# A change to a kernel

A Trainium2 kernel in raw Bass. Each change is traced through the code before it is run; then its result is given, and at the end why.

## The inputs

From the reference program:

~~~python
D_MODEL = 1024
BATCH = 1
SEQ = 512
DEPTH = 1
HEAD_DIM = 64
A_HEADS = 6
A_BRANCHES = ((128, 1), (512, 4), (2048, 16))
B_HEADS = 4
B_KEY_DIM = 32
B_VAL_DIM = 64
B_GATE_RANK = 16
B_GATE_TAU = 16.0
B_CHUNK = 16
C_HEADS = 6
C_BLOCK = 256
C_TOPK = 3
C_QCHUNK = 16
REL_BUCKETS = 32
REL_MAX_DIST = 2048
D_FF = 4 * D_MODEL
EPS = 1e-6
NEG_INF = -1e30
A_WIDTH = A_HEADS * HEAD_DIM
B_QK = B_HEADS * B_KEY_DIM
B_WIDTH = B_HEADS * B_VAL_DIM
C_WIDTH = C_HEADS * HEAD_DIM
MIX_WIDTH = A_WIDTH + B_WIDTH + C_WIDTH
IN_SIZES = (A_WIDTH, A_WIDTH, A_WIDTH, B_QK, B_QK, B_WIDTH, B_WIDTH, B_GATE_RANK, C_WIDTH, C_WIDTH, C_WIDTH)
IN_WIDTH = sum(IN_SIZES)
DEPTH_2 = 2
GRID_W = 64
CTX_LEN = 256
MLA_HEADS = 8
QK_NOPE = 64
QK_ROPE = 32
V_HEAD = 64
Q_LORA = 384
KV_LORA = 256
AXIS_ROPE = QK_ROPE // 2
ROPE_BASE = 10000.0
Q_BLOCK = 128
FNET_GROUPS = 4
FNET_GROUP_W = 64
FNET_W = FNET_GROUPS * FNET_GROUP_W
HYENA_W = 256
HYENA_CONV = 3
FILTER_EMB = 33
FILTER_ORDER = 64
OFF_Q = 0
def setup_inputs(seed=0):
    out = dict(first_inputs(seed))
    for name, value in second_inputs(seed + 1).items():
        if name != "x":
            out[name + "_2"] = value
    return out
def setup_inputs(seed=0):
    import zlib
    import numpy as np
    out = dict(_drawn_inputs(seed))
    spreads = {}
    factors = {'norm1_w': 3.53,
     'gla_b_a': 3.81,
     'gla_norm_w': 8.0,
     'norm2_w': 3.112,
     'final_norm_w': 2.7,
     'ctx_2': 4.752,
     'norm1_g_2': 3.416,
     'q_norm_g_2': 8.0,
     'kv_norm_g_2': 8.0,
     'hy_conv_b_2': 8.0,
     'hy_b1_2': 7.602,
     'hy_freq_2': 8.0,
     'hy_b2_2': 5.654,
     'norm2_g_2': 4.334}
    for name, (base, spread) in spreads.items():
        noise = np.random.default_rng([zlib.crc32(name.encode()), seed]).standard_normal(out[name].shape)
        drawn = base * np.exp(spread * noise) if base else spread * noise
        out[name] = __import__('jax').numpy.asarray(drawn.astype(out[name].dtype))
    for name, factor in factors.items():
        out[name] = (out[name] * factor).astype(out[name].dtype)
    return out
~~~

## The kernel

This version passes the check below. Parts that the changes do not touch are left out, as marked.

~~~python
import math
from contextlib import ExitStack
import numpy as np
import concourse.bass as bass
from concourse import mybir
F32 = mybir.dt.float32
F32R = mybir.dt.float32r
ALU = mybir.AluOpType
ACT = mybir.ActivationFunctionType
AX = mybir.AxisListType
P = 128
D = 1024
KT = D // P
S = 512
SC = 256
T2 = S + SC
DH = 64
EPS = 1e-6
A_HEADS = 6
B_HEADS, B_DK, B_DV, B_RANK, B_CHUNK, B_TAU = 4, 32, 64, 16, 16, 16.0
C_HEADS = 6
NCHUNK = S // B_CHUNK
REL_BUCKETS, REL_MAX = 32, 2048
# ... lines 24 to 26 left out
NOPE, ROPE = 64, 32
QL, KVL = 384, 256
HY = 256
SLOT = 1024
RING = 5
SPLIT_RING = 4
AHEAD = 2
GROUP = 4
NGROUP = 32 // GROUP
# ... lines 36 to 65 left out
    which = j // 16 * 8 + j % 8
    c["rope"] = np.tile(np.cos(ang)[:, which].T, (P // ROPE, 1))
# ... lines 68 to 75 left out
CONSTS = ["ident", "row", "spread", "mean64", "in_chunk", "not_first", "bucket_of", "log_reach", "rope", "rope_sin", "sign", "dft64"]
CONST_W = {"ident": P, "row": 11, "spread": P, "mean64": P, "in_chunk": P // B_CHUNK, "not_first": S,
# ... lines 78 to 92 left out
        step = 4 if L == S else 2
# ... lines 94 to 104 left out
        lo, hi = math.log(1e-2) / 1.5, math.log(1e-2) / 0.3
# ... lines 106 to 114 left out
    flat, at = [], {}
    for k, rows in out.items():
        at[k] = (len(flat), len(rows), rows[0].shape[1])
# ... lines 118 to 122 left out
def vec_plan():
    plan, at = {}, 0
# ... lines 125 to 129 left out
        at += n
# ... lines 131 to 137 stand in the diff
        self.sems, self.counts, self.at = {}, {}, {}
    def sem(self, name):
# ... lines 140 to 142 left out
    def did(self, name, key):
        name, part = PART_OF.get(name, (name, None))
        key = key if part is None else (part, key)
        assert (name, key) not in self.at, (name, key)
        self.counts[name] = self.counts.get(name, 0) + 1
        self.at[name, key] = self.counts[name]
        return self.sem(name), 1
    def when(self, name, key):
        name, part = PART_OF.get(name, (name, None))
        key = key if part is None else (part, key)
        return self.sem(name), (self.known[name, key] if self.known else 1)
class Dmas:
    def __init__(self, sem):
        self.sem, self.total = sem, 0
    def did(self):
        self.total += 16
        return self.sem, 16
def build(nc, dr, out_t, plan, known):
    with ExitStack() as top:
        led = Ledger(nc, top, known)
        did, when = led.did, led.when
# ... lines 164 to 171 left out
        WS = keep("weight_split", [P, SPLIT_RING, 2, SLOT], F32R)
        squares_at = free_at[0]
        SQ = keep("squares", [P, 2, T2])
        SQF = keep("shifted", [P, T2])
        X = keep("residual", [P, KT, T2])
        C = {n: keep("c_" + n, [P, CONST_W[n]]) for n in CONSTS if n not in ("bucket_of", "log_reach", "rope_sin")}
        vecs = keep("vecs", [P, VECS])
        MOD = keep("modulation", [P, 2, 2, 48])
        GS = keep("gain_scale", [P, 2, 2, 2, KT])
        gain_12 = keep("gain_of_both_norms", [P, KT])
        rs = keep("row_stats", [P, 1])
        norms = keep("filter_norms", [P, 2, 2])
        small = {name: keep("s_" + name, [P, cols]) for name, cols in (
            ("rel_bias", A_HEADS + C_HEADS), ("w_a2", P), ("fw1", 128), ("fw2", 128), ("fw3", 1024))}
        small_rows = {"rel_bias": REL_BUCKETS, "w_a2": B_RANK, "fw1": 33, "fw2": 64, "fw3": 64}
        arena = free_at[0] + 127 & ~127
        def place(name, shape, offset, dtype=F32):
            assert arena + offset + 4 * int(np.prod(shape[1:])) <= nc.sbuf_usable_end, name
            return nc.alloc_sbuf_tensor_at(name, shape, dtype, offset=arena + offset)
# ... lines 191 to 217 left out
        act_tmp_1 = place("hidden_tmp_1", [P, 2, S], 65536)
        squares_2 = place("squares_with_gain", [P, 2, S], 69632)
# ... lines 220 to 222 left out
        LAT = place("latents", [P, 5, T2], 0)
        KR = place("k_rope", [P, T2], 15360)
# ... lines 225 to 232 stand in the diff
        FE = place("fourier_even", [P, 512], 59424)
        FA = place("fourier_mid", [P, T2 // P, 512], 61472)
        VH = place("v_heads", [P, 2, MH * 2 * DH], 73760, F32R)
        OC = place("spectrum_odd", [P, 2, 512], 18432)
# ... lines 237 to 255 left out
        psum = top.enter_context(nc.psum_tensor("psum", [P, 8, 512], F32))
        X1, XB = [(0, S)], [(0, S), (S, T2)]
# ... lines 258 to 262 left out
        def vec(name, i=0, rows=P):
            return vecs[0:rows, VEC[name][0] + i:VEC[name][0] + i + 1]
        def bank(b, w=512, n=1):
            if n == 1:
                return psum[:, b, 0:w]
            return psum[:, b:b + 2, :].rearrange("p b w -> p (b w)")[:, 0:w]
# ... lines 269 to 275 left out
        bank_of = {}
        loads, load_at, split_at, split_use, done_with, next_split = [], {}, {}, {}, {}, {}
        inputs_first, inputs_rest, inputs_strips = (Dmas(led.sem("inputs_" + n)) for n in ("first", "rest", "strips"))
        inputs_context, inputs_late = Dmas(led.sem("inputs_context")), Dmas(led.sem("inputs_late"))
# ... lines 280 to 295 left out
        def lo_of(j):
            return "split_lo_pool" if j % 3 == 2 else "split_lo_vec"
        FINAL = 3 * P
        def sum_rows(nt, c):
            return FU[0:nt, 0, 0:P] if c == FINAL else SQ[0:nt, 1, c:c + P]
# ... lines 301 to 357 left out
        def mix_1_lo(t):
            return "mix1_pool" if OUT_ORDER.index(t) % 2 else "mix1_vec", ("lo", t)
# ... lines 360 to 417 left out
        IN2 = [(9, "conv", 2), (11, "conv", 4), (10, "conv", 3), (12, "conv", 5), (13, "rope", 0), (0, "latent", 0), (1, "latent", 1),
               (2, "latent", 2), (3, "latent", 3), (4, "latent", 4), (5, "fourier", 0), (6, "fourier", 1), (7, "conv", 0), (8, "conv", 1)]
        def two_on(name, m):
            return load_at[name(m + AHEAD)] if m + AHEAD < KT else load_at[name(m)] + AHEAD
        def in2_span(l, i):
            _, kind, j = IN2[i]
            return XB if kind == "rope" or kind == "latent" and j > 2 else ranges_of(l)
# ... lines 425 to 443 left out
        def tensor_program(pe):
# ... lines 445 to 447 left out
            def take(n=1, pool=None):
                kind = pool or ("pair" if n == 2 else "one")
                banks = pools.get(kind) or ([0, 2, 4, 6] if n == 2 else list(range(8)))
                b = banks[next_bank[kind] % len(banks)]
                next_bank[kind] += 1
                if pool is None:
                    next_bank["one" if n == 2 else "pair"] = (b + n) % 8 if n == 2 else (b // 2 + 1) % 4
                return b
            def wait_bank(*banks):
                for b in banks:
                    for name, key in freed.pop(b, ()):
                        pe.wait_ge(*when(name, key))
            def use_load(name, index, width=SLOT, split=False):
                i = len(loads)
                load_at[name, index] = i
                if split:
                    split_at[i] = len(split_use)
                    split_use[split_at[i]] = None
                loads.append((name, index, width, split))
                return i
            def keep_busy(n):
                b = take()
# ... lines 470 to 477 stand in the diff
                    for n, (squares, name, key) in enumerate(planes):
                        if n and idle:
                            keep_busy(idle)
                        pe.wait_ge(*when(name, key))
                        for t in range(nt):
                            m = pe.matmul(psum[0:nt, b, c:c + P], C["row"][:, 5 - t:5 - t + nt], squares[:, t * P:(t + 1) * P],
                                          start=n + t == 0, stop=n == len(planes) - 1 and t == nt - 1)
                m.then_inc(*did(tag + "_pe", "sums"))
                freed[b] = [freed_by]
            def sums_and_last(tag, sums, last, lo, hi, c=0):
                return (hi - lo) // P, c, [(sums[:, lo:hi], tag + "_vec", ("sum", KT - 2)), (last[:, lo:hi], tag + "_act", ("square", KT - 1))]
            def on_all_partitions(tag, nt, what="spread", c=0, r0=0, n=None, b=None):
                if b is None:
                    b = take(n or 2)
                    wait_bank(*range(b, b + (n or 2)))
                bank_of[tag, what] = b
                pe.wait_ge(*when(tag + "_vec", ("inverse", c)))
                for t in range(nt):
                    m = pe.matmul(psum[:, b + r0 + t // 4, t % 4 * P:(t % 4 + 1) * P], C["ident"][0:nt, t:t + 1].broadcast_to([nt, P]), sum_rows(nt, c),
                                  start=True, stop=True)
                    if t % 4 == 3 or t == nt - 1:
                        m.then_inc(*did(tag + "_pe", (what, r0 + t // 4)))
                return b
# ... lines 501 to 540 left out
            def product(tag, tiles, x, ranges, x_ready, evac, pool=None, order=range(KT)):
# ... lines 542 to 550 left out
                for k in range(KT):
                    for (i, _), b, load in zip(tiles, bs, at):
                        j = split_at[load]
                        w = WS[:, j % SPLIT_RING, :, order[k] * P:(order[k] + 1) * P]
                        if k == 0:
                            pe.wait_ge(*when(lo_of(j), j))
# ... lines 557 to 563 stand in the diff
                            split_use[j] = (tag, i)
                            for r in range(len(ranges)):
# ... lines 566 to 778 left out
            def mixers():
# ... lines 780 to 820 left out
                for _ in out:
                    pass
# ... lines 823 to 828 stand in the diff
                                sums_at, spread_at = (1, 4) if len(ranges) > 1 else (2, 6)
                                pair_in_parts(tag + "_up", [(f, w1(f)) for f in fs], HS, norm_tag, up_evac, sums_at, spread_at)
# ... lines 831 to 834 left out
                    elif g > 0:
                        for m in range(0, KT, 2):
                            j = split_at[use_load(*w2(g - 1, m // 2), split=True)]
                            pe.wait_ge(*when(lo_of(j), j))
# ... lines 839 to 845 stand in the diff
                                        pe.wait_ge(*when(tag + "_vec", ("lo", f, last_up(ranges, f))))
                                    w = WS[:, j % SPLIT_RING, :, (i * GROUP + jj) * P:(i * GROUP + jj + 1) * P]
# ... lines 848 to 880 left out
            def block_1():
# ... lines 882 to 884 left out
                for i in range(2, PARTED):
# ... lines 886 to 900 stand in the diff
                for lo, hi, nm in streams_of(l):
                    L, tag = hi - lo, f"filt{l}{nm}"
                    nt = L // P
# ... lines 904 to 944 left out
            def in_projection_2(l, norm_tag):
# ... lines 946 to 949 left out
                next(filt)
# ... lines 951 to 958 stand in the diff
                        bank_of[tag, i] = b
                    at = [use_load(*w, split=True) for _, w in pair]
                    steps = product_as_made(tag, pair, HS_2, X1, lambda k: part_ready(norm_tag + "a", k), evac, bs, at)
# ... lines 962 to 966 left out
                for i in range(2, 14):
                    if l and i == 4:
# ... lines 969 to 975 stand in the diff
                    if i == 10:
                        b = on_all_partitions(f"qn{l}", hi_all // P)
# ... lines 978 to 982 left out
            def mid(l):
# ... lines 984 to 1086 left out
                def back(lo, hi, nm):
                    L = hi - lo
# ... lines 1089 to 1219 left out
                    yield from product_as_made(out, tiles, HS_T2, halves_of(l), lambda i: ((f"mix2_{l}_act", ("hi", i)), mix2_lo(l, i)),
                                               lambda m, r: (out + "_vec", ("add", m, last_piece(halves_of(l), r))), bs, at, MIX2)
# ... lines 1222 to 1259 left out
        def vector_program(ve):
# ... lines 1261 to 1273 left out
            def square_sum(tag, n, buf, tmp, a, z):
                if n == 0 or n == KT - 1 and tag in LAST_APART:
                    return
                ve.wait_ge(*when(tag + "_act", ("square", n)))
                if n > 1:
                    ve.wait_ge(*when(tag + "_vec", ("sum", n - 1)))
                ve.tensor_tensor(buf[:, 0, a:z], buf[:, 0, a:z], tmp[:, a:z], ALU.add).then_inc(*did(tag + "_vec", ("sum", n)))
# ... lines 1281 to 1287 left out
                ve.tensor_tensor(SQ[:, 0, a:z], SQ[:, 0, a:z], SQ[:, 1, a:z], ALU.add).then_inc(*did(square_tag(norm, n, p) + "_vec", ("sum", n)))
# ... lines 1289 to 1295 left out
            def inverse(tag, nt, c=0):
                x = sum_rows(nt, c)
                ve.wait_ge(*when(tag + "_act", ("root", c)))
                ve.reciprocal(x, x).then_inc(*did(tag + "_vec", ("inverse", c)))
# ... lines 1300 to 1306 stand in the diff
                            ve.wait_ge(*when(tag + "_pe", (what, r)))
# ... lines 1308 to 1313 left out
                for t in range(KT):
                    if t + 1 < KT:
                        scaled(t + 1)
                    if t % 2:
                        yield
# ... lines 1319 to 1325 stand in the diff
                            ve.scalar_tensor_tensor(out=lo, in0=tmp, scalar=shift(t, r), in1=hi.bitcast(F32), op0=ALU.add,
                                                    op1=ALU.subtract).then_inc(*did(tag + "_vec", ("lo", t, r)))
# ... lines 1328 to 1333 left out
                        ve.scalar_tensor_tensor(out=x[:, a:z], in0=x[:, a:z], scalar=gain(t), in1=bank(bank_of[tag, "spread"] + r, z - a),
                                                op0=ALU.mult, op1=ALU.mult).then_inc(*did(tag + "_vec", ("scaled", t, r)))
# ... lines 1336 to 1347 left out
            def modulation():
                yield
                for n in range(48):
                    yield
                    ve.wait_ge(mod_sem[n % 4], 16 * (n // 4 + 1))
                    if n == 0:
                        ve.wait_ge(mod_cond, 32)
                    for v in range(2):
                        if n + v:
                            ve.wait_ge(*when("mod_vec", ("dot", n - 1, 1) if v == 0 else ("dot", n, 0)))
                        ve.tensor_tensor_reduce(out=mod_scratch[:, :], in0=mod_ring[:, n % 4, :], in1=cond[:, v, :], scale=1.0, scalar=0.0, op0=ALU.mult,
                                                op1=ALU.add, accum_out=MOD[:, 0, v, n:n + 1]).then_inc(*did("mod_vec", ("dot", n, v)))
                b0 = VEC["bmod_0"][0]
                ve.wait_ge(*when("mod_vec", ("dot", 47, 1)))
                for v in range(2):
                    ve.tensor_tensor(MOD[:, 0, v, :], MOD[:, 0, v, :], vecs[:, b0:b0 + 48], ALU.add).then_inc(*did("mod_vec", ("bias", v)))
                    ve.wait_ge(*when("mod_vec", ("bias", v)))
                    for w in range(2):
                        gains(0, v, w)
# ... lines 1367 to 1632 left out
                                ve.tensor_tensor(x, ps, x, ALU.add).then_inc(*did(tag + "_vec", ("add", m, p)))
# ... lines 1634 to 1637 left out
            def mlp(tag, w1, w2, HS, G, act_tmp, ranges, gate, work, sums, gained=None, next_norm=None):
                hi = ranges[-1][1]
                for g in range(NGROUP + 1):
# ... lines 1641 to 1658 left out
                    elif g > 0:
                        for m in range(0, KT, 2):
                            stage(*w2(g - 1, m // 2))
                            for i in range(2):
                                for p, (r, a, z, c) in enumerate(pieces_of(ranges)):
# ... lines 1664 to 1667 left out
                                    x, ps = X[:, m + i, a:z], psum[:, bank_of[tag, "down", g - 1, m + i] + r, c:c + z - a]
                                    if gate is None:
                                        ve.tensor_tensor(x, ps, x, ALU.add).then_inc(*did(tag + "_vec", ("down", g - 1, m + i, p)))
# ... lines 1671 to 1680 stand in the diff
            def add_down(tag, m, p, norm, gate):
                g, (_, a, z) = NGROUP - 1, parts_of(norm)[p]
# ... lines 1683 to 1687 left out
            def second_down(gate, gain, shift):
# ... lines 1689 to 1701 left out
                split_lo(last + 3)
# ... lines 1703 to 1723 stand in the diff
                mixers()
                out_projection("out1", lambda m: ("w_out1", m), X1, "n2", None, HS_T1, lambda t, r: vec("norm2", t), None)
                mlp("mlp1", lambda f: ("w_ff1", f), lambda g, m: ("w_ff2", (g, m)), HS_T1, G1, act_tmp_1, X1, None, beside_mlp(), "n3", "n3g")
                between_blocks()
            def filters(l):
                yield
                saved = 0
                for si, (lo, hi, nm) in enumerate(streams_of(l)):
                    L, tag = hi - lo, f"filt{l}{nm}"
                    nt = L // P
                    def sine(which, dst, ps, bias_name):
                        d, n_ = dst[0:64, 0:L], fturns[0:64, 0:L]
                        ve.tensor_scalar(d, ps, vec(bias_name, 0, 64), vec(f"ffr_{l}", 0, 64), ALU.add, ALU.mult).then_inc(*did(tag + "_vec", ("sine", which)))
                        magic = 1.5 * 2 ** 23
                        ve.wait_ge(*when(tag + "_vec", ("sine", which)))
                        ve.tensor_scalar(n_, d, 1.0 / (2 * math.pi), magic, ALU.mult, ALU.add).then_inc(*did(tag + "_vec", ("turns", which)))
                        ve.wait_ge(*when(tag + "_vec", ("turns", which)))
                        ve.tensor_scalar(n_, n_, magic, None, ALU.subtract).then_inc(*did(tag + "_vec", ("whole", which)))
# ... lines 1742 to 1748 left out
                            ve.scalar_tensor_tensor(out=d, in0=n_, scalar=-c, in1=d, op0=ALU.mult, op1=ALU.add).then_inc(*did(tag + "_vec", ("less", which, i)))
                        ve.wait_ge(*when(tag + "_vec", ("less", which, 2)))
                        ve.tensor_scalar(d, d, 3.1415925, -3.1415925, ALU.min, ALU.max).then_inc(*did(tag + "_vec", ("angle", which)))
# ... lines 1752 to 1780 left out
                                ve.tensor_tensor(fh1[:, :], fh1[:, :], fraw[:, j, :], ALU.add).then_inc(*did(tag + "_vec", ("abs", t)))
# ... lines 1782 to 1785 left out
            def in_projection_2(l):
# ... lines 1787 to 1793 left out
                def conv(i, j):
                    for r, (a, z) in enumerate(RG):
                        ps = psum[:, bank_of[tag, i] + r, 0:z - a]
# ... lines 1797 to 1804 left out
                    ve.tensor_tensor(U[:, 2 + i, 0:hi_all], U[:, 2 + i, 0:hi_all], U[:, 4 + i, 0:hi_all], ALU.mult).then_inc(*did(tag + "_vec", ("z", i)))
                def rope_key(i):
                    a, z = XB[0]
                    ps = psum[:, bank_of[tag, i], 0:z - a]
# ... lines 1809 to 1815 stand in the diff
                                            op1=ALU.mult).then_inc(*did(tag + "_vec", "rope_swapped_cos"))
                    ve.wait_ge(k_sin_sem, 16 * (l + 1))
                    ve.tensor_tensor(SQ[96:128, 0, 0:S], ps[64:96], k_sin[64:96, :], ALU.mult).then_inc(*did(tag + "_vec", "rope_sin"))
                    ve.scalar_tensor_tensor(out=SQ[64:96, 1, 0:S], in0=ps[96:128], scalar=minus, in1=k_sin[96:128, :], op0=ALU.mult,
                                            op1=ALU.mult).then_inc(*did(tag + "_vec", "rope"))
                    ve.wait_ge(*when(tag + "_vec", "rope"))
                    ve.tensor_tensor(KR[64:128, a:z], SQ[64:128, 0, 0:S], SQ[64:128, 1, 0:S], ALU.add).then_inc(*did(tag + "_vec", "rope_key"))
                def evac(i):
# ... lines 1824 to 1834 left out
                            ve.tensor_copy(dst[:, j, a:z], psum[:, bank_of[tag, i] + r, 0:z - a]).then_inc(*did(tag + "_vec", ("keep", i, r)))
# ... lines 1836 to 1840 left out
                if l == 0:
# ... lines 1842 to 1850 stand in the diff
                    stage("w_in2", (l, IN2[i][0]))
# ... lines 1852 to 1868 left out
            def mid(l):
# ... lines 1870 to 1876 left out
                    ve.tensor_tensor(FA[:, t, :], ps, up, ALU.add).then_inc(*did(tag + "_vec", ("plus", t)))
                    ve.wait_ge(*when(tag + "_vec", ("plus", t)))
                    ve.tensor_tensor(up, ps, up, ALU.subtract).then_inc(*did(tag + "_vec", ("less", t)))
# ... lines 1880 to 1903 left out
                        ve.tensor_copy(IN[1][:, t, 0:HY], IN[0][:, t, 0:HY]).then_inc(*did(tag + "_vec", ("z_in", nm, t)))
# ... lines 1905 to 1913 left out
                    ve.tensor_tensor(x[:, 0, :], ps, odd, ALU.add).then_inc(*did(tag + "_vec", ("plus_odd", nm, f, cs)))
                    a, b = (ps, odd) if cs == 0 else (odd, ps)
                    ve.tensor_tensor(x[:, 1, :], a, b, ALU.subtract).then_inc(*did(tag + "_vec", ("less_odd", nm, f, cs)))
# ... lines 1917 to 1925 left out
                        ve.tensor_tensor(rr, re[:, :, 0:HY], re[:, :, HY:512], ALU.mult).then_inc(*did(tag + "_vec", ("y_rr", nm, f)))
                        combine(nm, f, 1)
                        ve.wait_ge(*when(tag + "_vec", ("less_odd", nm, f, 1)))
                        ve.tensor_tensor(ii, im[:, :, 0:HY], im[:, :, HY:512], ALU.mult).then_inc(*did(tag + "_vec", ("y_ii", nm, f)))
# ... lines 1930 to 1947 left out
                def back(si, lo, hi, nm):
                    L = hi - lo
# ... lines 1950 to 2069 left out
            def block_2(l):
                RG = ranges_of(l)
# ... lines 2072 to 2078 stand in the diff
                mid(l)
                attention_2(l)
# ... lines 2081 to 2091 left out
        def scalar_program(ac):
# ... lines 2093 to 2106 left out
            def fetch(dst, src, group):
                ac.dma_start(dst, src).then_inc(*group.did())
            def square(tag, n, src, dsts, a, z, gain=1.0):
                dst = dsts[0] if n == 0 else dsts[1 + n % (len(dsts) - 1)]
                if n > len(dsts) - 1:
                    ac.wait_ge(*when(tag + "_vec", ("sum", n - len(dsts) + 1)))
                ac.activation(dst[:, a:z], src[:, a:z], ACT.Square, scale=gain).then_inc(*did(tag + "_act", ("square", n)))
# ... lines 2114 to 2129 left out
            def root_table(n):
                ac.activation(rs[:, 0:1], vec("eps"), ACT.Sqrt).then_inc(*did("table_act", n))
# ... lines 2132 to 2141 stand in the diff
                            continue
                        ac.activation(hi, tmp, ACT.Identity, bias=shift(t, r), scale=1.0).then_inc(*did(tag + "_act", ("hi", t, r)))
                        if t % 2:
                            if t > 1:
                                ac.wait_ge(*when(tag + "_pool", ("lo", t - 2, r)))
                            ac.activation(SQF[:, a:z], tmp, ACT.Identity, bias=shift(t, r), scale=1.0).then_inc(*did(tag + "_act", ("whole", t, r)))
                    yield
# ... lines 2149 to 2352 left out
            def mlp(tag, w1, w2, G, act_tmp, ranges, work, sums, gained=None, next_norm=None):
                hi = ranges[-1][1]
                for g in range(NGROUP + 1):
# ... lines 2356 to 2383 left out
                    elif g > 0:
                        for m in range(0, KT, 2):
                            stage(*w2(g - 1, m // 2))
# ... lines 2387 to 2393 stand in the diff
                for _ in work:
                    pass
            def down_squares(tag, m, p, norm):
                ac.wait_ge(*when(tag + "_vec", ("down", NGROUP - 1, m, ("part", p))))
                square_part(norm, m, p)
            def second_down(shift):
# ... lines 2400 to 2412 left out
                split_hi(last + 3)
# ... lines 2414 to 2439 stand in the diff
            def filters(l):
                yield
                for si, (lo, hi, nm) in enumerate(streams_of(l)):
                    L, tag = hi - lo, f"filt{l}{nm}"
                    nt = L // P
# ... lines 2445 to 2637 left out
            def block_2(l):
                RG = ranges_of(l)
                shift = lambda t, r: MOD[:, l, r, t:t + 1]
# ... lines 2641 to 2647 stand in the diff
                tag = f"l{l}n2"
                out_projection(f"out2_{l}", lambda m: ("w_out2", (l, m)), halves_of(l), tag, HS_T2, lambda t, r: MOD[:, l, r, 24 + t:25 + t])
# ... lines 2650 to 2655 left out
        def gpsimd_program(po):
            at = [0]
            def split_lo(upto):
                while at[0] <= upto and at[0] < len(loads):
# ... lines 2660 to 2666 left out
                    po.tensor_tensor(WS[:, k, 1, 0:w], ring_of(i, 0, w), WS[:, k, 0, 0:w].bitcast(F32), ALU.subtract).then_inc(*did("split_lo_pool", j))
# ... lines 2668 to 2678 stand in the diff
            def out_projection(name, norm, HS, shift):
# ... lines 2680 to 2769 left out
            def split_mix(l):
                hi = ranges_of(l)[-1][1]
                for i in range(KT):
                    name, key = mix2_lo(l, i)
# ... lines 2774 to 2780 stand in the diff
                            for f in fs:
                                stage(*w1(f))
                            for f in fs:
                                for p, (a, z) in enumerate(up_spans(ranges, f)):
# ... lines 2785 to 2795 stand in the diff
                    tag = f"filt{l}{nm}"
# ... lines 2797 to 2845 left out
            def attention_2(l):
# ... lines 2847 to 2857 left out
                if l == 0:
                    po.memset(QH[96:128, :, S:T2], 0.0).then_inc(*did(tag + "_pool", "no_turn"))
                    for h in range(MH):
# ... lines 2861 to 2865 left out
                        po.tensor_copy(QH[64:96, h % 3, S:T2], q_turn[m:m + 32, S:T2]).then_inc(*did(tag + "_pool", ("q_context", h)))
                po.wait_ge(*when(tag + "_pool", ("q_context", MH - 1) if l == 0 else ("k_rope", 2)))
# ... lines 2868 to 2881 stand in the diff
                    po.wait_ge(*when("l1n1a_pool", ("lo", KT - 1, 0)))
                po.dma_start(k_sin[64:128, :], dr["c_rope_sin"][64:128, :]).then_inc(k_sin_sem, 16)
# ... lines 2884 to 3058 left out
~~~

## The check

Each version is built for the chip and then run in the instruction-level simulator with its race detector on. The run must end, and the outputs must be finite and agree with the reference within bounds. A version can fail by a data race, a semaphore race, a deadlock, NaN or inf, wrong values, a read of memory that it has not written, or a refusal by the build. The simulator fills memory that was never written with NaN and refuses most reads of bytes that still belong to an earlier tile.

## Change 1, to the kernel above

~~~diff
--- before.py
+++ after.py
@@ -131,7 +131,8 @@
     return plan, at
 VEC, VECS = vec_plan()
 PART_OF = {f"{norm}{part}_{engine}": (f"{norm}_{engine}", part)
-           for norm in ("n2", "l0n2", "l1n1", "l1n2") for part in "ab" for engine in ("pe", "vec", "act", "pool")}
+           for norm, parts in (("n2", "ab"), ("l0n2", "ab"), ("l1n1", "ab"), ("l1n2", "ab"), ("n3", "c"))
+           for part in parts for engine in ("pe", "vec", "act", "pool")}
 class Ledger:
     def __init__(self, nc, stack, known):
         self.nc, self.stack, self.known = nc, stack, known
@@ -225,8 +226,11 @@
         FU = place("fourier_in", [P, 2, T2], 18432)
         U = place("conv_out", [P, 6, T2], 24576)
         HS_2 = place("normed_in", [P, 2, KT, T2], 43008, F32R)
+        HS_2X = place("normed_in_x", [P, 2, KT, S], 43008, F32R)
+        HS_2C = place("normed_in_context", [P, 2, KT, T2 - S], 75776, F32R)
         fh1, fh2, fturns = (place("filter_" + n, [P, S], 92192 + 2048 * i) for i, n in enumerate(("h1", "h2", "turns")))
         fraw = place("filter_raw", [P, 2, 512], 98336)
+        final_rows = place("final_rows", [P, S], 98336)
         fboth = place("filter_pair", [P, 2, 2, HY], 102432)
         H2 = place("mix_2", [P, KT, T2], 86240)
         IN = [place("spectrum_in_" + n, [P, S // P, 512], 43040 + 8192 * i) for i, n in enumerate(("cos", "sin"))]
@@ -470,8 +474,12 @@
                 wait_bank(b)
                 for _ in range(n):
                     pe.matmul(psum[0:32, b, 0:P], C["ident"][:, 0:32], C["ident"][:, :], start=True, stop=True)
-            def token_sums(tag, parts, freed_by, idle=4):
-                b = take()
+            def moving(x, part, k, lo, hi):
+                if x is not None:
+                    return x[:, part, k, lo:hi]
+                return HS_2X[:, part, k, lo:hi] if hi <= S else HS_2C[:, part, k, lo - S:hi - S]
+            def token_sums(tag, parts, freed_by, idle=4, b=None):
+                b = take() if b is None else b
                 bank_of[tag, "sums"] = b
                 wait_bank(b)
                 for nt, c, planes in parts:
@@ -557,7 +565,7 @@
                             wait_bank(*range(b, b + len(ranges)))
                         for part_w, part_x in ((0, 0), (0, 1), (1, 0)):
                             for r, (lo, hi) in enumerate(ranges):
-                                m = pe.matmul(psum[:, b + r, 0:hi - lo], w[:, part_w, :], x[:, part_x, k, lo:hi],
+                                m = pe.matmul(psum[:, b + r, 0:hi - lo], w[:, part_w, :], moving(x, part_x, k, lo, hi),
                                               start=k == 0 and part_w + part_x == 0, stop=k == KT - 1 and part_w == 1)
                         if k == KT - 1:
                             m.then_inc(*did("gemm", (tag, i)))
@@ -823,6 +831,12 @@
             def mlp(tag, w1, w2, HS, G, ranges, norm_tag, next_norm=None):
                 up_evac = lambda f, r: (tag + "_act", ("relu", f, min(r, last_up(ranges, f))))
                 for g in range(NGROUP + 1):
+                    if tag == "mlp1" and g == 5:
+                        token_sums("n3c", [(2, 0, [(SQ[:, 0, S:T2], "n3c_vec", ("sum", KT - 1))])], ("n3c_vec", "mean"), b=1)
+                    if tag == "mlp1" and g == 6:
+                        wait_bank(3)
+                        on_all_partitions("n3c", 2, "both", 2 * P, b=3)
+                        freed[3] = [("n3c_vec", ("scaled", KT - 1, 0))]
                     if g < NGROUP:
                         for fs in ([(0, 1), (2,), (3,)] if g == 0 else [(g * GROUP + j,) for j in range(GROUP)]):
                             if fs == (0, 1):
@@ -839,7 +853,7 @@
                             for i in range(2):
                                 b = take(2)
                                 bank_of[tag, "down", g - 1, m + i] = b
-                                wait_bank(b, b + 1)
+                                wait_bank(*range(b, b + len(ranges)))
                                 for jj in range(GROUP):
                                     f = (g - 1) * GROUP + jj
                                     if m + i == 0:
@@ -886,15 +900,6 @@
                     product("out1", [(i, ("w_out1", i))], HS_T1, X1, None, lambda i, r: ("out1_vec", ("add", i, r)))
                 out_and_norm("out1", [(i, ("w_out1", i)) for i in range(PARTED, KT)], HS_T1, "n2")
                 mlp("mlp1", lambda f: ("w_ff1", f), lambda g, m: ("w_ff2", (g, m)), HS_T1, G1, X1, "n2")
-                token_sums("n3", [(2, 2 * P, [(SQ[:, 0, S:T2], "n3c_vec", ("sum", KT - 1))]), sums_and_last("n3", SQ[:, 0, :], SQ[:, 1, :], 0, S),
-                                  sums_and_last("n3g", squares_2[:, 0, :], squares_2[:, 1, :], 0, S, P)], ("n3_vec", "mean"))
-                keep_busy(8)
-                b = on_all_partitions("n3", 4, "both", P)
-                on_all_partitions("n3", 2, "both", 2 * P, 1, b=b)
-                freed[b] = freed[b + 1] = [("n3_vec", ("scaled", 7, 1))]
-                b = on_all_partitions("n3", 4, "final", FINAL, n=1)
-                freed[b] = [("n3_vec", "first_block_done")]
-                keep_busy(6)
             def filters(l):
                 yield
                 pe.wait_ge(inputs_late.sem, LATE)
@@ -951,8 +956,34 @@
                 evac = lambda i, r: in2_evac(l, i, r)
                 pair = [(i, ("w_in2", (l, IN2[i][0]))) for i in range(2)]
                 if l == 0:
-                    x_ready = lambda k: ((norm_tag + "_act", ("hi", k, 1)), (norm_tag + ("_pool" if k % 2 else "_vec"), ("lo", k, 1)))
-                    product(tag, pair, HS_2, in2_span(l, 0), x_ready, evac)
+                    bs = [take(2) for _ in pair]
+                    for (i, _), b in zip(pair, bs):
+                        bank_of[tag, i] = b
+                    at = [use_load(*w, split=True) for _, w in pair]
+                    def context_product(n):
+                        j, b = split_at[at[n]], bs[n] + 1
+                        pe.wait_ge(*when(lo_of(j), j))
+                        wait_bank(b)
+                        for k in range(KT):
+                            for part_w, part_x in ((0, 0), (0, 1), (1, 0)):
+                                pe.matmul(psum[:, b, 0:T2 - S], WS[:, j % SPLIT_RING, part_w, k * P:(k + 1) * P], HS_2C[:, part_x, k, :],
+                                          start=k == 0 and part_w + part_x == 0, stop=k == KT - 1 and part_w == 1)
+                    pe.wait_ge(*when("n3c_act", ("hi", KT - 1, 0)))
+                    pe.wait_ge(*when("n3c_vec", ("lo", KT - 2, 0)))
+                    pe.wait_ge(*when("n3c_pool", ("lo", KT - 1, 0)))
+                    context_product(0)
+                    token_sums("n3", [(4, 0, [(SQ[:, 0, 0:S], "n3_vec", ("sum", KT - 2)), (SQF[:, 0:S], "n3_act", ("square", KT - 1))]),
+                                      sums_and_last("n3g", squares_2[:, 0, :], squares_2[:, 1, :], 0, S, P)], ("n3_vec", "gained"), 0)
+                    context_product(1)
+                    b = on_all_partitions("n3", 4, "both", P, n=1)
+                    freed[b] = [("n3_vec", ("scaled", KT - 1, 0))]
+                    x_ready = lambda k: ((norm_tag + "_act", ("hi", k, 0)), (norm_tag + ("_pool" if k % 2 else "_vec"), ("lo", k, 0)))
+                    steps = product_as_made(tag, pair, HS_2X, X1, x_ready, evac, bs, at, places=[(0, 0)])
+                    for step, _ in enumerate(steps):
+                        if step == 4:
+                            b = on_all_partitions("n3", 4, "final", FINAL, n=1)
+                            freed[b] = [("n3_act", "final")]
+                            next_bank["pair"] = (bs[1] // 2 + 1) % 4
                 else:
                     bs = [take(2) for _ in pair]
                     for (i, _), b in zip(pair, bs):
@@ -969,7 +1000,7 @@
                         for k in range(KT - 2, KT):
                             for name, key in part_ready(norm_tag + "b", k):
                                 pe.wait_ge(*when(name, key))
-                    product(tag, [(i, ("w_in2", (l, IN2[i][0])))], HS_2, in2_span(l, i), None, evac)
+                    product(tag, [(i, ("w_in2", (l, IN2[i][0])))], HS_2 if l else None, in2_span(l, i), None, evac)
                     next(filt, None)
                     if i == 8:
                         token_sums(f"qn{l}", [(hi_all // P, 0, [(SQ[:, 0, 0:hi_all], f"qn{l}_vec", ("sum", 2))])], (f"qn{l}_act", ("root", 0)))
@@ -1300,7 +1331,7 @@
             def normed_split(tag, HS, ranges, gain, shift, what="spread"):
                 for _ in normed_steps(tag, HS, ranges, gain, shift, what):
                     pass
-            def normed_steps(tag, HS, ranges, gain, shift, what="spread"):
+            def normed_steps(tag, HS, ranges, gain, shift, what="spread", at=0):
                 def scaled(t):
                     for r, (a, z) in enumerate(ranges):
                         if t == 0:
@@ -1319,7 +1350,7 @@
                         continue
                     for r, (a, z) in enumerate(ranges):
                         ve.wait_ge(*when(tag + "_act", ("hi", t, r)))
-                        tmp, hi, lo = SQ[:, t % 2, a:z], HS[:, 0, t, a:z], HS[:, 1, t, a:z]
+                        tmp, hi, lo = SQ[:, t % 2, a:z], HS[:, 0, t, a - at:z - at], HS[:, 1, t, a - at:z - at]
                         if shift is None:
                             ve.tensor_tensor(lo, tmp, hi.bitcast(F32), ALU.subtract).then_inc(*did(tag + "_vec", ("lo", t, r)))
                         else:
@@ -1671,10 +1702,12 @@
                                     else:
                                         ve.scalar_tensor_tensor(out=x, in0=ps, scalar=gate(m + i, a), in1=x, op0=ALU.mult,
                                                                 op1=ALU.add).then_inc(*did(tag + "_vec", ("down", g - 1, m + i, p)))
-                                if g == NGROUP:
+                                if g == NGROUP and not gained:
                                     square_sum(sums, m + i, SQ, SQ[:, 1, :], 0, hi)
-                                    if gained:
-                                        square_sum(gained, m + i, squares_2, squares_2[:, 1, :], 0, hi)
+                                elif g == NGROUP and m + i:
+                                    n = m + i - 1
+                                    square_sum(gained, n, squares_2, squares_2[:, 1, :], 0, hi)
+                                    square_sum(sums, n, SQ, SQF if n % 2 else SQ[:, 1, :], 0, hi)
                             next(work, None)
                 for _ in work:
                     pass
@@ -1703,21 +1736,24 @@
                 for _ in normed_part(norm, 1, HS_2, gain, shift):
                     pass
             def beside_mlp():
-                yield from modulation()
-                for _ in range(3):
+                for n, _ in enumerate(modulation()):
+                    if 16 <= n < 16 + KT:
+                        square_sum("n3c", n - 16, SQ, SQ[:, 1, :], S, T2)
+                    if n == 37:
+                        ve.wait_ge(*when("n3c_pe", "sums"))
+                        ve.tensor_scalar(sum_rows(2, 2 * P), psum[0:2, bank_of["n3c", "sums"], 0:P], D * EPS, None, ALU.add).then_inc(*did("n3c_vec", "mean"))
+                    if n == 40:
+                        inverse("n3c", 2, 2 * P)
                     yield
-                for t in range(KT):
-                    square_sum("n3c", t, SQ, SQ[:, 1, :], S, T2)
-                    yield
+                ve.wait_ge(*when("mod_vec", ("gain", 0, 1, 1)))
+                yield from normed_steps("n3c", HS_2C, [(S, T2)], lambda t, _: GS[:, 0, 0, 1, t:t + 1], lambda t, _: MOD[:, 0, 1, t:t + 1], "both", S)
             def between_blocks():
                 ve.wait_ge(*when("n3_pe", "sums"))
                 ps = psum[:, bank_of["n3", "sums"], :]
                 ve.tensor_scalar(sum_rows(4, FINAL), ps[0:4, 0:P], D * EPS, None, ALU.add).then_inc(*did("n3_vec", "sums"))
                 ve.wait_ge(*when("n3_vec", "sums"))
                 ve.scalar_tensor_tensor(out=sum_rows(4, P), in0=sum_rows(4, FINAL), scalar=EPS, in1=ps[0:4, P:2 * P], op0=ALU.mult, op1=ALU.add).then_inc(*did("n3_vec", "gained"))
-                ve.tensor_scalar(sum_rows(2, 2 * P), ps[0:2, 2 * P:3 * P], D * EPS, None, ALU.add).then_inc(*did("n3_vec", "mean"))
                 inverse("n3", 4, P)
-                inverse("n3", 2, 2 * P)
                 inverse("n3", 4, FINAL)
                 ve.tensor_tensor(gain_12[:, :], vecs[:, VEC["final1"][0]:VEC["final1"][0] + KT], GS[:, 0, 0, 0, :], ALU.mult).then_inc(*did("n3_vec", "gain"))
             def block_1():
@@ -1809,7 +1845,7 @@
                     ve.wait_ge(*when("gemm", (tag, i)))
                     ve.wait_ge(inputs_rest.sem, REST)
                     ve.wait_ge(inputs_late.sem, LATE)
-                    ve.wait_ge(*(when("n3_pool", ("lo", 7, 1)) if l == 0 else when("l1n1a_pool", ("lo", 7, 0))))
+                    ve.wait_ge(*(when("n3_pool", ("lo", 7, 0)) if l == 0 else when("l1n1a_pool", ("lo", 7, 0))))
                     cos, minus, plus = C["rope"], C["sign"][96:128, 0:1], C["sign"][96:128, 1:2]
                     ve.tensor_tensor(SQ[64:96, 0, 0:S], ps[64:96], cos[64:96, :], ALU.mult).then_inc(*did(tag + "_vec", "rope_cos"))
                     ve.scalar_tensor_tensor(out=SQ[96:128, 1, 0:S], in0=ps[96:128], scalar=plus, in1=cos[96:128, :], op0=ALU.mult,
@@ -1842,9 +1878,9 @@
                     split_lo(load_at["w_in2", (l, IN2[1][0])] + 2)
                     for t in range(KT):
                         if t == 0:
-                            ve.wait_ge(*when("n3_pe", ("final", 0)))
-                            ve.wait_ge(*when("n3_vec", ("scaled", 7, 1)))
-                        m = ve.scalar_tensor_tensor(out=X[:, t, 0:S], in0=X[:, t, 0:S], scalar=vec("final1", t), in1=bank(bank_of["n3", "final"]),
+                            ve.wait_ge(*when("n3_act", "final"))
+                            ve.wait_ge(*when("n3_vec", ("scaled", 7, 0)))
+                        m = ve.scalar_tensor_tensor(out=X[:, t, 0:S], in0=X[:, t, 0:S], scalar=vec("final1", t), in1=final_rows[:, :],
                                                     op0=ALU.mult, op1=ALU.mult)
                     m.then_inc(*did("n3_vec", "first_block_done"))
                 for i in range(2, 14):
@@ -2072,7 +2108,7 @@
                 shift = lambda t, r: MOD[:, l, r, t:t + 1]
                 if l == 0:
                     ve.wait_ge(*when("n3_vec", "gain"))
-                    normed_split("n3", HS_2, XB, lambda t, r: gain_12[:, t:t + 1] if r == 0 else GS[:, 0, 0, 1, t:t + 1], shift, "both")
+                    normed_split("n3", HS_2X, X1, lambda t, r: gain_12[:, t:t + 1], shift, "both")
                 else:
                     second_down(lambda m, a: MOD[:, 0, 0 if a < S else 1, 40 + m:41 + m], lambda t, r: GS[:, 1, 0, r, t:t + 1], shift)
                 in_projection_2(l)
@@ -2132,10 +2168,10 @@
             def normed_split(tag, HS, ranges, shift):
                 for _ in normed_steps(tag, HS, ranges, shift):
                     pass
-            def normed_steps(tag, HS, ranges, shift):
+            def normed_steps(tag, HS, ranges, shift, at=0):
                 for t in range(KT):
                     for r, (a, z) in enumerate(ranges):
-                        tmp, hi = SQ[:, t % 2, a:z], HS[:, 0, t, a:z]
+                        tmp, hi = SQ[:, t % 2, a:z], HS[:, 0, t, a - at:z - at]
                         ac.wait_ge(*when(tag + "_vec", ("scaled", t, r)))
                         if shift is None:
                             ac.copy(hi, tmp).then_inc(*did(tag + "_act", ("hi", t, r)))
@@ -2387,7 +2423,7 @@
                             if g == NGROUP:
                                 for i in range(2):
                                     ac.wait_ge(*when(tag + "_vec", ("down", g - 1, m + i, last_piece(ranges, len(ranges) - 1))))
-                                    square(sums, m + i, X[:, m + i, :], [SQ[:, 0, :], SQ[:, 1, :]], 0, hi)
+                                    square(sums, m + i, X[:, m + i, :], [SQ[:, 0, :], SQ[:, 1, :]] + ([SQF] if gained else []), 0, hi)
                                     if gained:
                                         square(gained, m + i, X[:, m + i, :], [squares_2[:, 0, :], squares_2[:, 1, :]], 0, hi, vec("final1", m + i))
                             next(work, None)
@@ -2414,26 +2450,30 @@
                 for _ in normed_part(norm, 1, HS_2, shift):
                     pass
             def beside_mlp():
-                for _ in range(1 + 48):
+                for n in range(1 + 48):
+                    if n == 8:
+                        for t in (KT - 2, KT - 1):
+                            ac.wait_ge(*when(*mix_1_lo(t)))
+                        for name in ("fw1", "fw3"):
+                            fetch(small[name][0:small_rows[name], :], dr[name], inputs_late)
+                        for name in ("rope", "dft64"):
+                            fetch(C[name][:, :], dr["c_" + name], inputs_late)
+                        fetch(X[:, :, S:T2], dr["ctx_t"], inputs_context)
+                    if n == 16:
+                        ac.wait_ge(inputs_context.sem, 16)
+                    if 16 <= n < 16 + KT:
+                        square("n3c", n - 16, X[:, n - 16, :], [SQ[:, 0, :], SQ[:, 1, :]], S, T2)
+                    if n == 38:
+                        x = sum_rows(2, 2 * P)
+                        ac.wait_ge(*when("n3c_vec", "mean"))
+                        ac.activation(x, x, ACT.Sqrt, scale=1.0 / D).then_inc(*did("n3c_act", ("root", 2 * P)))
                     yield
-                for t in (KT - 2, KT - 1):
-                    ac.wait_ge(*when(*mix_1_lo(t)))
-                for name in ("fw1", "fw3"):
-                    fetch(small[name][0:small_rows[name], :], dr[name], inputs_late)
-                for n in ("rope", "dft64"):
-                    fetch(C[n][:, :], dr["c_" + n], inputs_late)
-                fetch(X[:, :, S:T2], dr["ctx_t"], inputs_context)
-                for _ in range(3):
-                    yield
-                ac.wait_ge(inputs_context.sem, 16)
-                for t in range(KT):
-                    square("n3c", t, X[:, t, :], [SQ[:, 0, :], SQ[:, 1, :]], S, T2)
-                    yield
+                yield from normed_steps("n3c", HS_2C, [(S, T2)], lambda t, _: MOD[:, 0, 1, t:t + 1], S)
             def block_1():
                 mixers()
                 out_projection("out1", lambda m: ("w_out1", m), X1, "n2", HS_T1, None)
                 mlp("mlp1", lambda f: ("w_ff1", f), lambda g, m: ("w_ff2", (g, m)), G1, act_tmp_1, X1, beside_mlp(), "n3", "n3g")
-                for nt, c, step in ((4, P, "gained"), (2, 2 * P, "mean"), (4, FINAL, "sums")):
+                for nt, c, step in ((4, P, "gained"), (4, FINAL, "sums")):
                     x = sum_rows(nt, c)
                     ac.wait_ge(*when("n3_vec", step))
                     ac.activation(x, x, ACT.Sqrt, scale=1.0 / D).then_inc(*did("n3_act", ("root", c)))
@@ -2641,7 +2681,9 @@
                 if l == 1:
                     second_down(shift)
                 else:
-                    normed_split("n3", HS_2, XB, shift)
+                    normed_split("n3", HS_2X, X1, shift)
+                    ac.wait_ge(*when("n3_pe", ("final", 0)))
+                    ac.copy(final_rows[:, :], bank(bank_of["n3", "final"])).then_inc(*did("n3_act", "final"))
                 in_projection_2(l)
                 mid(l)
                 attention_2(l)
@@ -2668,11 +2710,16 @@
             def stage(name, index):
                 split_lo(load_at[name, index] + AHEAD)
             def normed_split(tag, HS, ranges, shift):
-                for t in range(1, KT, 2):
-                    for r, (a, z) in enumerate(ranges):
+                for _ in normed_steps(tag, HS, ranges, shift):
+                    pass
+            def normed_steps(tag, HS, ranges, shift, at=0):
+                for t in range(KT):
+                    for r, (a, z) in enumerate(ranges if t % 2 else ()):
                         po.wait_ge(*when(tag + "_act", ("hi" if shift is None else "whole", t, r)))
                         whole = SQ[:, 1, a:z] if shift is None else SQF[:, a:z]
-                        po.tensor_tensor(HS[:, 1, t, a:z], whole, HS[:, 0, t, a:z].bitcast(F32), ALU.subtract).then_inc(*did(tag + "_pool", ("lo", t, r)))
+                        po.tensor_tensor(HS[:, 1, t, a - at:z - at], whole, HS[:, 0, t, a - at:z - at].bitcast(F32),
+                                         ALU.subtract).then_inc(*did(tag + "_pool", ("lo", t, r)))
+                    yield
             def normed_part(norm, p, HS, shift):
                 tag, a, z = parts_of(norm)[p]
                 normed_split(tag, HS, [(a, z)], shift)
@@ -2774,7 +2821,7 @@
                     if name.endswith("_pool"):
                         po.wait_ge(*when(f"mix2_{l}_act", ("hi", i)))
                         po.tensor_tensor(mix2_part(1, i, hi), H2[:, MIX2[i], 0:hi], mix2_part(0, i, hi).bitcast(F32), ALU.subtract).then_inc(*did(name, key))
-            def mlp(tag, w1, w2, act_tmp, ranges, next_norm=None):
+            def mlp(tag, w1, w2, act_tmp, ranges, next_norm=None, work=iter(())):
                 for g in range(NGROUP + 1):
                     if g < NGROUP:
                         for fs in ([(0, 1), (2,), (3,)] if g == 0 else [(g * GROUP + j,) for j in range(GROUP)]):
@@ -2785,11 +2832,18 @@
                                     x = act_tmp[:, f % 2, a:z]
                                     po.wait_ge(*when(tag + "_act", ("hi", f, p)))
                                     po.tensor_tensor(x, x, x, ALU.mult).then_inc(*did(tag + "_pool", ("square", f, p)))
+                            for f in fs:
+                                next(work, None)
                     if g == NGROUP and next_norm:
                         split_lo(load_at[w2(g - 1, KT // 2 - 1)])
                     elif g > 0:
                         for m in range(0, KT, 2):
                             stage(*w2(g - 1, m // 2))
+                            next(work, None)
+            def beside_mlp():
+                for _ in range(1 + 48):
+                    yield
+                yield from normed_steps("n3c", HS_2C, [(S, T2)], 1, S)
             def filters(l):
                 yield
                 for si, (lo, hi, nm) in enumerate(streams_of(l)):
@@ -2868,14 +2922,14 @@
             def block_1():
                 mixers()
                 out_projection(lambda m: ("w_out1", m), "n2", HS_T1, None)
-                mlp("mlp1", lambda f: ("w_ff1", f), lambda g, m: ("w_ff2", (g, m)), act_tmp_1, X1)
+                mlp("mlp1", lambda f: ("w_ff1", f), lambda g, m: ("w_ff2", (g, m)), act_tmp_1, X1, work=beside_mlp())
             def block_2(l):
                 RG = ranges_of(l)
                 tag = f"l{l}n2"
                 last = load_at["w_in2", (l, IN2[0][0])] - 1
                 if l == 0:
-                    normed_split("n3", HS_2, XB, 1)
-                    po.wait_ge(*when("n3_pool", ("lo", KT - 1, 1)))
+                    normed_split("n3", HS_2X, X1, 1)
+                    po.wait_ge(*when("n3_pool", ("lo", KT - 1, 0)))
                 else:
                     split_lo(last + 2)
                     normed_part("l1n1", 0, HS_2, 1)
~~~

### Trace

1. Hunks in order.
 - `PART_OF`: the `n3c_*` names now share the `n3_*` semaphores under part "c".
 - Placements: `HS_2X`, `HS_2C`, `final_rows`.
 - PE: `moving`, and `b=` in `token_sums`.
 - PE `mlp`: n3c sums in bank 1 at g=5, and its spread in bank 3 at g=6. The down products wait for one bank when there is one range.
 - The PE n3 block after `mlp1` is removed. `in_projection_2(0)` gets `context_product`, n3 sums, "both" and "final".
 - Vector: `at` offset, delayed square sums with `SQF`, n3c inside `beside_mlp`, `between_blocks` without the context mean, `final_rows` as operand.
 - Scalar: context fetch at n=8, squares at 16 to 23, root at 38, `normed_steps`, a copy to `final_rows`.
 - Pool: `normed_steps` as a generator, with `work` in `mlp`.

2. Space. `HS_2X` is 2·8·512·4 = 32768 bytes, 43008 to 75776. `HS_2C` is 2·8·256·4 = 16384 bytes, 75776 to 92160, exactly where `HS_2` ended. During `mlp1`, `act_tmp_1` ends at 69632 and `squares_2` at 73728, both below `HS_2C`. `final_rows` is 98336 to 100384, inside `fraw`. The modulation buffers' places are left out. The first n3c normalisation write follows the vector wait on `("gain", 0, 1, 1)`, after the last dot product, so an overlap with the modulation ring would still be ordered.

3. Shared semaphores. Could an n3c wait be met by an n3 increment? Each of `n3_pe`, `n3_vec`, `n3_act`, `n3_pool` is raised by a single engine in its program order, and `did` numbers the increments in that order. The keys carry "c", so the assertion holds. Closed.

4. The work counters. The old schedule needed 49 + 3 + 8 = 60 steps; 8 steps per group (4 in group 0 and 4 in the last pass) gives 64. With that count, g=5 holds steps 36 to 43, g=6 44 to 51 and g=7 52 to 59. The vector `next(work)` in the up part is left out. Squares and sums run at 16 to 23, so `("sum", 7)` exists before PE's g=5 sums. The mean is step 37, the root 38, the inverse 40, and PE's spread stands at the start of g=6. Normalisation is steps 49 to 56. Pool makes 4 + 7·8 + 4 = 64 calls, enough for its 57.

5. Could bank 1 or 3 stall PE? `freed[3]` waits for `("scaled", 7, 0)`, near step 55. If an up product took bank 3 in g=6 or g=7, PE would wait for a vector step standing behind that same product. The visible products take pairs starting at 0, 2, 4, 6, and the down line now waits only on `range(b, b + len(ranges))`, one even bank for X1. With ups taken as pairs likewise, the up and down products of g=6 and g=7 stay out of odd banks. The product's own `take` is left out, so this rests on the printed pattern.

6. SQ and SQF reuse. n3c uses columns 512 to 767 for squares and scaled rows; n3 uses 0 to 511. The exception is `sum_rows(2, 2 * P)` = `SQ[0:2, 1, 256:384]`. PE reads it at g=6; the scalar engine writes those columns at g=8, after it has waited for n3c's "scaled", which waited for PE's "both". `scaled(0)` overwrites the summed plane only after vector waited for `n3c_pe` "sums". Closed.

7. The delayed square sums. With three destinations, n=1 goes to `SQF`, n=2 to `SQ[:,1]`, n=3 to `SQF`, n=7 to `SQF`. Square n from 3 on waits for sum n−2, which matches the buffer reuse; square 2 first uses `SQ[:,1]`. Vector reads `SQF if n % 2 else SQ[:, 1, :]`, the same choice. At step m+i = k vector makes down k, then gained k−1, then sums k−1; scalar at k waits for down k, sum k−2, then gained k−1. No cycle arises. The last sum is 6, and PE adds `SQF` with `("square", 7)`. Right.

8. Context fetch at n=8 rather than after 49: the same two `mix_1_lo` waits precede it, `inputs_late` keeps its total, and the squares wait for `inputs_context` at 16.

9. `context_product(0)` precedes the n3 sums. Who splits its weights, if vector is still to run `between_blocks`? The last `stage(*w2(7, 3))` splits to load + 2, which covers both first `w_in2` loads on every splitting engine. With `SPLIT_RING` 4 those slots need only w2(7,0) and w2(7,1) finished. No deadlock. It waits on hi 7 of scalar, lo 6 of vector and lo 7 of Pool, the last writer on each engine.

10. Banks there: with pairs at 0 and 2, the singles are 4 (sums), 5 (both), 6 (final); `idle=0` keeps `keep_busy` from taking more. `next_bank["pair"]` then returns to 4, and the later products find `freed` entries "gained", "scaled" and `n3_act` "final". Each single has its reader named. Does `bs[n] + 1` have a `freed` entry after the conv reads it? `product_as_made`, which would set it, is left out, as is its `places` parameter; the printed call gives only X1. This stays open.

11. `final_rows`: scalar waits for `("final", 0)`, copies PSUM to SBUF, and increments; vector waits before reading. PE issues "final" at step 4, which needs only early hi and lo, so scalar's copy after its normalisation cannot block it. `fraw` depends on the vector's filter sines; their exact place is left out, but the printed `range(2, 14)` loop follows the final multiply.

12. Accumulation. The Trainium skill's PSUM page says a group's first matmul clears bits over its whole bank and quadrants. The n3 and n3g groups share a bank but run one after the other, and context and X products lie in different banks, so no open group is cut. `moving` maps 512–768 to `HS_2C` 0–256, correct for latents and conv alike.

13. Weighing: no printed line gives a certain fault. The riskiest new access is the interleaved `HS_2C` normalisation, closed by the three `n3c` waits before `context_product(0)`. The residue is the release of the context banks `bs[n] + 1`, where an omission would show as a race. The forecast is a pass.

Verdict before the run: it passes the check (chance of passing: 70 in 100).

### Result

The version passed the check. It also gave the right result on a Trainium2 chip.

## Why change 1 passed

A near version failed with a data race:

~~~text
RaceCondition: Single-core race (core 0)
READ(gain_scale_65) without proper synchronization with prior op WRITE(gain_scale_65) which is DVE instruction #720, but this READ is only synchronized with DVE instructions through #719.
Prior Instruction I-14631 : DVE TensorScalarPtr wait:S[mod_vec]>=100 out=[dt.float32@gain_scale_65_set+8:[[64, 128], [1, 8]]] in=[dt.float32@modulation_64_set+56:[[192, 128], [1, 8]], 1, dt.float32@vecs_63_set+37:[[233, 128], [1, 8]]] op0=AluOpType.add reverse0=False op1=AluOpType.mult reverse1=False apply_transpose=False is_tensor_scalar_addr=False is_scalar_tensor_tensor=True is_tensor_tensor_scan=False negate_second_output=False  update:S[mod_vec]++1
[cut]
~~~

From that version to this one:

~~~diff
--- before.py
+++ after.py
@@ -1746,4 +1746,5 @@
                         inverse("n3c", 2, 2 * P)
                     yield
+                ve.wait_ge(*when("mod_vec", ("gain", 0, 1, 1)))
                 yield from normed_steps("n3c", HS_2C, [(S, T2)], lambda t, _: GS[:, 0, 0, 1, t:t + 1], lambda t, _: MOD[:, 0, 1, t:t + 1], "both", S)
             def between_blocks():
~~~

The easiest break was the gain read on VectorE. `modulation()` ends with `gains(0, v, w)`, and in the same call `beside_mlp` goes on to `normed_steps`, which takes `GS[:, 0, 0, 1, t:t + 1]` as a per-partition scalar. The wait that keeps it right is `ve.wait_ge(*when("mod_vec", ("gain", 0, 1, 1)))`.

The near version lacked only that line. Its message names the write: `gain_scale_65_set+8` is `GS[:, 0, 0, 1, :]`, and `modulation_64_set+56` is `MOD[:, 0, 1, 8:16]`. That write waits for `mod_vec` at 100: 96 dots, one bias, two gains, the second bias. It raises the count to 101. The message is cut before the reader's instruction; the reader is likely the first `scaled` operation. The wait printed in `scaled` is for PE's n3c spread, and the last `mod_vec` wait printed before it, at 100, covers only what came before #720, so it was ordered through #719 only. The gain keyed `(0, 1, 1)` should bring 102, and VectorE alone raises this semaphore, so the wait covers the write.

The deciding rule is in the message and in the Trainium skill's VectorE page: program order on VectorE does not make a read after a write safe; a semaphore does. That page also says one intervening VectorE operation removes the stale read it measured, so harm on a chip is unclear; no chip run of the near version is shown.

The trace in hindsight. The forecast was right, but the trace did not examine the risk that the near version exposed. Step 2 quoted the deciding wait only against an overlap with the modulation ring, never for the `GS` read; step 13 ranked the `HS_2C` interleaving first and closed it with the three `n3c` waits.

Step 10 is false in one value: "`next_bank["pair"]` then returns to 4". With its `bs[1]` at bank 2, `(bs[1] // 2 + 1) % 4` is 2, the index that selects bank 4.

Steps 4, 5, 9, 10 and 11 lean on left-out lines: the vector's up-part `next(work)`, product's `take`, other engines' staging, `product_as_made` and the filter's use of `fraw`. The pass settles step 10's open doubt about releasing `bs[n] + 1`, for the simulator and the chip run.

To carry over. When work is moved directly behind the code that produces its operands on VectorE, check that each per-partition scalar it reads, here a slice of `GS`, has a semaphore wait or an explicit drain that covers its last write, because that engine's order alone does not cover it.
